# A change to a kernel

A Trainium2 kernel in Tile for eight cores. Each change is traced through the code before it is run; then its result is given, and at the end why.

## The inputs

From the reference program:

~~~python
D_MODEL = 1024
BATCH = 1
SEQ = 512
DEPTH = 2
F32 = jnp.float32
CTX_LEN = 256
GRID_W = 64
BRANCH_WIDTH = D_MODEL // 2
N_BRANCH = 3
POOL_GROUPS = 4
POOL_WINDOWS = (2, 4, 8, 16)
POOL_WIDTH = BRANCH_WIDTH
POOL_GDIM = POOL_WIDTH // POOL_GROUPS
M_HEADS = 4
M_HDIM = BRANCH_WIDTH // M_HEADS
M_WIDTH = M_HEADS * M_HDIM
M_CHUNK = 128
A_HDIM = 64
A_Q_HEADS = BRANCH_WIDTH // A_HDIM
A_KV_HEADS = A_Q_HEADS // 4
A_GROUP = A_Q_HEADS // A_KV_HEADS
A_Q_WIDTH = A_Q_HEADS * A_HDIM
A_KV_WIDTH = A_KV_HEADS * A_HDIM
WINDOW = 128
A_BLOCK = 128
ROPE_BASE = 10000.0
ROPE_PAIRS = A_HDIM // 4
D_FF = ((8 * D_MODEL + 3 * 256 - 1) // (3 * 256)) * 256
SPLIT_SIZES = (POOL_WIDTH, M_WIDTH, M_WIDTH, M_WIDTH, M_WIDTH, 2 * M_HEADS, 2 * M_HEADS,
               A_Q_WIDTH, A_KV_WIDTH, A_KV_WIDTH, N_BRANCH * D_MODEL)
IN_WIDTH = sum(SPLIT_SIZES)
DN_ALPHA = (2 * DEPTH) ** 0.25
DN_BETA = (8 * DEPTH) ** -0.25
LN_EPS = 1e-5
_drawn_inputs = setup_float32
def setup_float32(seed: int = 0) -> dict:
    key = jax.random.key(0)
    ks = jax.random.split(key, 24)
    L = DEPTH
    def nrm(k, shape, s):
        return jax.random.normal(k, shape, F32) * s
    return {
        'x': nrm(ks[0], (BATCH, SEQ, D_MODEL), 1.0),
        'c': nrm(ks[1], (BATCH, D_MODEL), 1.0),
        'ctx': nrm(ks[2], (BATCH, CTX_LEN, D_MODEL), 1.0),
        'c_ctx': nrm(ks[3], (D_MODEL,), 1.0),
        'w_mod': nrm(ks[4], (L, D_MODEL, 6 * D_MODEL), 0.5 * D_MODEL ** -0.5),
        'b_mod': nrm(ks[5], (L, 6 * D_MODEL), 0.01),
        'w_in': nrm(ks[6], (L, D_MODEL, IN_WIDTH), D_MODEL ** -0.5),
        'pool_w': nrm(ks[7], (L, POOL_GROUPS, POOL_GDIM, POOL_GDIM), POOL_GDIM ** -0.5),
        'pool_scale': 1.0 + nrm(ks[8], (L, POOL_WIDTH), 0.02),
        'm_b_i': nrm(ks[9], (L, 2, M_HEADS), 0.1),
        'm_b_f': jnp.linspace(3.0, 6.0, M_HEADS, dtype=F32) + nrm(ks[10], (L, 2, M_HEADS), 0.1),
        'm_norm_w': 1.0 + nrm(ks[11], (L, M_WIDTH), 0.02),
        'attn_sink': nrm(ks[12], (L, A_KV_HEADS, A_GROUP), 0.5),
        'w_branch': nrm(ks[13], (L, N_BRANCH, BRANCH_WIDTH, D_MODEL), BRANCH_WIDTH ** -0.5),
        'w_out': nrm(ks[14], (L, D_MODEL, D_MODEL), DN_BETA * D_MODEL ** -0.5),
        'ln1_g': 1.0 + nrm(ks[15], (L, D_MODEL), 0.02),
        'ln1_b': nrm(ks[16], (L, D_MODEL), 0.02),
        'ln2_g': 1.0 + nrm(ks[17], (L, D_MODEL), 0.02),
        'ln2_b': nrm(ks[18], (L, D_MODEL), 0.02),
        'w_ffn_gate': nrm(ks[19], (L, D_MODEL, D_FF), D_MODEL ** -0.5),
        'w_ffn_up': nrm(ks[20], (L, D_MODEL, D_FF), D_MODEL ** -0.5),
        'w_ffn_down': nrm(ks[21], (L, D_FF, D_MODEL), DN_BETA * D_FF ** -0.5),
    }
def setup_float32(seed=0):
    import zlib
    import numpy as np
    out = dict(_drawn_inputs(seed))
    spreads = {}
    factors = {'ctx': 3.78,
     'c_ctx': 3.193,
     'b_mod': 8.0,
     'pool_scale': 37.85,
     'm_b_i': 25.349,
     'm_norm_w': 60.675,
     'attn_sink': 64.0}
    for name, (base, spread) in spreads.items():
        noise = np.random.default_rng([zlib.crc32(name.encode()), seed]).standard_normal(out[name].shape)
        drawn = base * np.exp(spread * noise) if base else spread * noise
        out[name] = __import__('jax').numpy.asarray(drawn.astype(out[name].dtype))
    for name, factor in factors.items():
        out[name] = (out[name] * factor).astype(out[name].dtype)
    return out
def setup_inputs():
    return {k: jnp.asarray(v).astype(jnp.bfloat16) for k, v in setup_float32(0).items()}
~~~

## The kernel

This version passes the check below. Parts that the changes do not touch are left out, as marked.

~~~python
import numpy as np
import ml_dtypes
import concourse.bass as bass
from concourse import mybir
CORES = ("core_a", "core_b", "hbm")
F32 = mybir.dt.float32
BF = mybir.dt.bfloat16
A = mybir.AluOpType
AF = mybir.ActivationFunctionType
ALPHA = 4.0 ** 0.25
EPS = 1e-5
GROUP = [list(range(8))]
# ... lines 13 to 24 left out
    return np.ascontiguousarray(np.asarray(a, dtype=np.float32).astype(ml_dtypes.bfloat16))
def _tables():
# ... lines 27 to 61 left out
    t["rope"] = _bf(np.concatenate([np.tile(cos, (2, 1)), np.tile(sin, (2, 1))], axis=1))
    bands = np.zeros((8, 128, 5 * 128))
# ... lines 64 to 77 left out
    mk = np.zeros((2, 128, 2 * (4 * 256 + 2 * 384)))
    selb = np.zeros((2, 38, 6 * 128))
    oneh = np.zeros((2, 128, 6 * 12))
    s6 = np.zeros((2, 38, 6))
    for par in range(2):
        qx = 256 * par + np.arange(256)
        qc = 128 * par + np.arange(128)
        o = 0
        for d in range(2):
            for b in range(6):
                if b < 4:
                    tt = 128 * b + i
                    ok = (tt[:, None] <= qx[None, :]) if d == 0 else (tt[:, None] >= qx[None, :])
                    mk[par, :, o:o + 256] = np.where(ok, 0.0, NEG)
                    o += 256
                else:
                    tt = 128 * (b - 4) + i
                    ok = (tt[:, None] <= qc[None, :]) if d == 0 else (tt[:, None] >= qc[None, :])
                    mk[par, :, o + 256:o + 384] = np.where(ok, 0.0, NEG)
                    o += 384
            for s in range(3):
# ... lines 99 to 103 left out
                selb[par, 32 * d + seq, (d * 3 + s) * 128:(d * 3 + s + 1) * 128] = 1.0
                oneh[par, :, (d * 3 + s) * 12 + 6 * d + seq] = 1.0
    t["mk"] = _bf(mk)
    t["selb"] = selb.astype(np.float32)
    t["oneh"] = oneh.astype(np.float32)
    return t
def kernel(tc, ins, outs):
    nc = tc.nc
    V, S, PE, G, SP = nc.vector, nc.scalar, nc.tensor, nc.gpsimd, nc.sync
# ... lines 113 to 115 left out
    ppar = PE.snap(ppid % 2)
    vpid = V.partition_id()
    with (
        tc.sbuf_pool(name="const", bufs=1) as cp,
# ... lines 120 to 130 stand in the diff
            h, c = divmod(c, d["nd"] // 2)
            return h * 4 + c * d["ng"] + g
        STR = {
            "x": dict(ng=2, tn=64, F=512, nd=4, T=512, ti=0, o=0),
# ... lines 135 to 139 left out
        def load_mod(l, c0, nb, tags):
# ... lines 141 to 143 left out
            for i, tag in enumerate(tags):
                w = ap_.tile([128, jn, nb * 128], BF, name=f"wmod{l}_{c0}_{i}", tag=tag)
                ws.append(w)
            b = wp.tile([1, nb * 128], BF, name=f"bmod{l}_{c0}", tag="bm4" if nb == 4 else "bm")
            return ws, b, src, l, c0, nb
        def fetch_mod(t):
            ws, b, src, l, c0, nb = t
            jn = 8 // len(ws)
            for i, w in enumerate(ws):
                hold(w)
                SP.dma_start(out=w[:], in_=src[:, i * jn:(i + 1) * jn, bass.ds(pid * (nb * 128) + c0, nb * 128)])
            SP.dma_start(out=b[:], in_=ins["b_mod"][l:l + 1, bass.ds(pid * (nb * 128) + c0, nb * 128)])
        HOLD = [None]
        def hold(t):
            if HOLD[0] is not None:
                v = t[0:1]
                while len(v.shape) > 2:
                    v = v[:, 0]
                V.tensor_copy(v[:, 0:1], HOLD[0])
        xin = {}
        def load_x(s, nm, eng):
            d = STR[s]
            t = ap_.tile([128, d["F"]], BF, name=f"xin{s}", tag=f"xb{s}")
            for g in range(d["ng"]):
                eng.dma_start(out=t[g * d["tn"]:(g + 1) * d["tn"], :], in_=ins[nm][0][:, g * d["F"]:(g + 1) * d["F"]])
            xin[s] = t
        av = cp.tile([128, 256], F32, name="av")
        cbf = cp.tile([128, 576], BF, name="cbf")
        load_x("x", "x", S)
        S.dma_start(out=av[:], in_=tb["av"][:, :])
        wmA = load_mod(0, 0, 2, ["bigA"])
        fetch_mod(wmA)
        load_x("c", "ctx", G)
        S.dma_start(out=cbf[:], in_=tb["cbf"][:, :])
        IDB, SWAP, MPREV, MNEXT, SEL = (cbf[:, 0:128], cbf[:, 128:256], cbf[:, 256:384], cbf[:, 384:512], cbf[:, 512:576])
        cf = cp.tile([128, 5 * 128 + 76], F32, name="cf")
        IDF, JF, TRIF, TRIB, ONES = (cf[:, i * 128:(i + 1) * 128] for i in range(5))
        I38, PM = cf[0:38, 640:678], cf[0:38, 678:716]
        STR["x"]["AV"], STR["c"]["AV"] = av[:, 0:128], av[:, 128:256]
        def win_parts(l):
# ... lines 184 to 186 left out
            def part(nm, pieces):
                t = wp.tile([128, 8, sum(n for _, n in pieces)], BF, name=f"{nm}_{l}", tag=nm)
# ... lines 189 to 193 left out
                w[nm] = t
            def first():
                part("wA", [(pid * 64, 64), (kv * 64 + 3216, 64), (h * 128 + 1536, 128), (slice(2560, 2576), 16)])
                b16 = wp.tile([128, 16], BF, name=f"b16{l}")
                SP.dma_start(out=b16[:, 0:8], in_=ins["m_b_i"][l].flatten().unsqueeze(0).to_broadcast([128, 8]))
                SP.dma_start(out=b16[:, 8:16], in_=ins["m_b_f"][l].flatten().unsqueeze(0).to_broadcast([128, 8]))
                w["b16"] = b16
                nsk = wp.tile([1, 1], BF, name=f"nsk{l}")
                SP.dma_start(out=nsk[:], in_=ins["attn_sink"][l].flatten().unsqueeze(0)[:, bass.ds(pid, 1)])
                w["sink"] = nsk
                part("wQK", [(pid * 64 + 2576, 64), (kv * 64 + 3088, 64)])
            def second():
                part("wK", [(h * 128 + 1024, 128)])
                part("wQO", [(h * 128 + 512, 128), (h * 128 + 2048, 128)])
            def third():
# ... lines 209 to 215 stand in the diff
                ("selb", [38, 768], F32, tb["selb"][bass.ds(pid % 2, 1), :, :].rearrange("o p f -> (o p) f")),
# ... lines 217 to 222 stand in the diff
        def load_mid(l, w):
            wb = ins["w_branch"][l]
            def ld(nm, shape, src, rows=slice(0, 128)):
                t = wp.tile(shape, BF, name=f"{nm}_{l}", tag=nm)
                hold(t[rows])
                SP.dma_start(out=t[rows], in_=src)
                w[nm] = t
# ... lines 230 to 239 left out
        def load_ln(l, w):
            for nm in ("ln1_g", "ln1_b", "ln2_g", "ln2_b"):
                for s in ("x", "c") if l == 0 else ("x",):
                    d = STR[s]
                    t = wp.tile([128, d["F"]], BF, name=f"{nm}{s}_{l}", tag=nm + s)
                    hold(t)
                    for g in range(d["ng"]):
                        SP.dma_start(out=t[g * d["tn"]:(g + 1) * d["tn"], :], in_=ins[nm][l:l + 1, g * d["F"]:(g + 1) * d["F"]].to_broadcast([d["tn"], d["F"]]))
                    w[nm + s] = t
        def prep_mid(l, w, after):
            sc4f = wp.tile([128, 8], F32, name=f"sc4f_{l}", tag="sc4f")
            V.tensor_copy(sc4f[0:1, 0:1], after)
            V.tensor_copy(sc4f[:], w["sc4"][:])
            w1s = wp.tile([128, 4, 128], BF, name=f"w1s_{l}", tag="w1s")
            w0s = wp.tile([128, 4, 128], BF, name=f"w0s_{l}", tag="w0s")
# ... lines 255 to 268 stand in the diff
                S.copy(w0p[:, hf * 4:hf * 4 + 4, :], q[:].rearrange("p (r c) -> p r c", r=4))
            w["w0p"], w["w1s"] = w0p, w1s
        def load_ffn(l, w):
            g = wp.tile([128, 8, 352], BF, name=f"wg_{l}", tag="wg")
# ... lines 273 to 283 left out
        apad = cp.tile([128, 2, 38], F32, name="apad")
        G.memset(apad[:], 0.0)
        zz12 = cp.tile([128, 6], F32, name="zz12")
        G.memset(zz12[:], 0.0)
        zz = cp.tile([38, 128], F32, name="zz")
        G.memset(zz[:], 0.0)
        negM = cp.tile([38, 128], F32, name="negM")
        G.memset(negM[:], 0.0)
        mhalf = cp.tile([128, 1], F32, name="mhalf")
# ... lines 293 to 300 stand in the diff
        V.tensor_copy(dum[:, 14:15], dum[:, bass.ds(vpid, 1)])
        S.activation(dum[:, 13:14], dum[:, 12:13], AF.Tanh)
        c2t = sp_.tile([128, 16], F32, name="c2t")
        S.activation(c2t[:], c2[:].rearrange("p j t -> p (j t)"), AF.Tanh, scale=0.5)
        c2s = cp.tile([128, 8, 2], BF, name="c2s")
        c2u = sp_.tile([128, 16], F32, name="c2u")
        V.scalar_tensor_tensor(c2u[:], c2t[:], 1.0, c2[:].rearrange("p j t -> p (j t)"), A.add, A.mult)
        V.tensor_scalar(c2s[:].rearrange("p j t -> p (j t)"), c2u[:], 0.5, None, A.mult)
        def exchange(o, i, pat, kind="repeat"):
            with tc.collective(replica_groups=GROUP, shared_outs=[o], sems=1) as cc:
                (recv,) = cc.sems
                inc = cc.remote_dma_broadcast_einops(o, i, remote_sem=recv, **{kind: pat})
                cc.wait_inc(recv, inc, acquire=[o])
# ... lines 314 to 320 stand in the diff
                PE.matmul(p[:, b * 2:b * 2 + 2], lhsT=bmod[:, b * 128:(b + 1) * 128], rhs=ones2[:, 0:2], start=False, stop=True)
            mine = cp.tile([128, 2 * nb], F32, name=f"modmine{nm}")
            V.tensor_copy(mine[:], p[:, 0:2 * nb])
            ma = cp.tile([128, 8, 2 * nb], F32, name=f"modall{nm}")
            exchange(ma[:], mine[:], "R p f -> S p R f")
            return ma[:].rearrange("p r (b t) -> p (r b) t", b=nb)
        def mod_scale(mv):
            V.tensor_scalar(mv, mv, 1.0, None, A.add)
            return mv
        def mod_gate(l, nm, view, base):
            g = cp.tile([128, 2], F32, name=f"{nm}_{l}")
            V.tensor_scalar(g[:], view[:, bass.ds(vpid + base, 1), :].rearrange("p o t -> p (o t)"), 0.5, None, A.mult)
            return g
        def pow_rstd(r):
            G.tensor_tensor(r, r, mhalf[0:r.shape[0], :], A.pow)
        def stats(src, d):
# ... lines 337 to 340 left out
            V.scalar_tensor_tensor(mv[:, 1:2], mv[:, 0:1], mv[:, 0:1], mv[:, 1:2], A.mult, A.add)
            p = ps((128, 2))
# ... lines 343 to 346 left out
            V.scalar_tensor_tensor(r[:], s2[:, 0:1], s2[:, 0:1], s2[:, 1:2], A.mult, A.subtract)
            V.tensor_scalar(r[:], r[:], -1.0, EPS, A.mult, A.add)
            pow_rstd(r[:])
            return s2[:, 0:1], r[:]
        def ln_norm(s, src):
            d = STR[s]
            mu, r = stats(src[:], d)
            xn = ap_.tile([128, d["F"]], BF, name="xn", tag=f"xb{s}")
            V.tensor_scalar(xn[:], src[:], mu, r, A.subtract, A.mult)
            nh = d["nd"] // 2
            pT = []
            for h in range(2):
                p = ps((128, 256), BF)
# ... lines 360 to 363 left out
        def modulate(s, pT, sc, sh):
# ... lines 365 to 367 left out
            for h in range(2):
                m = ap_.tile([128, 4, tn], BF, name="hmine", tag=f"hm{h}{s}")
                for c in range(nh):
                    for g in range(d["ng"]):
# ... lines 372 to 374 left out
                        if h == 0:
                            V.tensor_scalar(m[:, c * d["ng"] + g, :], src, a, b, A.mult, A.add)
                        else:
                            S.activation(m[:, c * d["ng"] + g, :], src, AF.Identity, scale=a, bias=b)
                mine.append(m)
            return mine
        def gather_h(mines, name):
            outs_, ins_, res = [], [], {}
            for s, mine in mines.items():
                d = STR[s]
                hT = ap_.tile([128, 8, d["T"]], BF, name=f"h{s}{name}", tag=f"h{s}")
# ... lines 386 to 390 left out
            with tc.collective(replica_groups=GROUP, shared_outs=outs_, sems=1) as cc:
                (recv,) = cc.sems
                inc = 0
                for o_, i_ in zip(outs_, ins_):
                    inc += cc.remote_dma_broadcast_einops(o_, i_, remote_sem=recv, repeat="R p k t -> S p k R t")
                cc.wait_inc(recv, inc, acquire=outs_)
            return res
        def mod_gather(s, pT, sc, sh, name):
            return gather_h({s: modulate(s, pT, sc, sh)}, name)[s]
        WP0, WP1 = win_parts(0), win_parts(1)
        W = [WP0[0], WP1[0]]
        WP0[1]()
        mA = modulation(0, wmA, 2, "0a")
# ... lines 404 to 407 left out
        for s in ("x", "c"):
            xres[s] = ap_.tile([128, STR[s]["F"]], F32, name="xres", tag=f"xres{s}", bufs=2)
            V.tensor_copy(xres[s][:], xin[s][:])
            pT0[s] = ln_norm(s, xres[s])
        hT = gather_h({s: modulate(s, pT0[s], sc1, mA[:, 0:8, :]) for s in ("x", "c")}, "a")
        HOLD[0] = hT["c"][0:1, 0, 0:1]
# ... lines 414 to 425 stand in the diff
            streams = ("x",) if last else ("x", "c")
            NQ = 256 if last else 384
            nslot = 2 if last else 3
            def xr(k):
# ... lines 430 to 437 stand in the diff
            fill = []
            tg = ap_.tile([128, 3, 768], F32, name="tg", tag="tg")
            oT = ap_.tile([128, 384], F32, name="oT")
# ... lines 441 to 455 stand in the diff
                    for k in range(8):
# ... lines 457 to 463 stand in the diff
                    fill.pop(0)()
            pvv = ap_.tile([128, 6, 257], BF, name="pvv")
            G.memset(pvv[:, :, 256:257], 1.0)
            gt = ap_.tile([128, 12, 8], F32, name="gt")
            b16v = w["b16"][:].rearrange("p (t d h) -> p d t h", t=2, d=2)
            for b in range(6):
                p = ps((128, 512))
# ... lines 471 to 473 left out
                S.copy(pvv[:, b, 0:256], p[:, 0:256])
# ... lines 475 to 478 left out
                V.tensor_tensor(
                    gt[:, f:bb + 1:bb - f, :].rearrange("p d (t h) -> p d t h", t=2),
                    p[:, 256:272].rearrange("p (t d h) -> p d t h", t=2, d=2),
                    b16v, A.add)
            gs = sp_.tile([128, 12, 2], F32, name="gs")
# ... lines 484 to 509 stand in the diff
            PE.matmul(bp[:, 0:6], lhsT=TRIF, rhs=lf[:, 0:6], start=False, stop=False, skip_group_check=True)
            PE.matmul(bp[:, 6:12], lhsT=TRIB, rhs=lf[:, 6:12], start=False, stop=False, skip_group_check=True)
            PE.matmul(bpv[:, :, 1:6], lhsT=ONES, rhs=lfp[:, :, 0:5], start=False, stop=True, skip_group_check=True)
            Bc = sp_.tile([128, 12], F32, name="Bc")
# ... lines 514 to 534 stand in the diff
            pre = sp_.tile([38, 1], F32, name="pre")
            V.reduce_max(pre[:], pmx[:], axis=mybir.AxisListType.X)
# ... lines 537 to 575 stand in the diff
                        if j > 0:
                            srcs.append((j - 1, 3))
                        if j < nb - 1:
                            srcs.append((j + 1, 4))
                        for i, (sb, bi) in enumerate(srcs):
                            PE.matmul(p[:, j * 128:(j + 1) * 128], lhsT=pvv[:, tb0 + sb, 0:64], rhs=bands[:, bi * 128:(bi + 1) * 128], start=i == 0, stop=i == len(srcs) - 1)
                    S.copy(ubA[0:64, o:o + nb * 128], p[:, 0:nb * 128])
                return go
            fill.append(pool_fill(0, 4, 0))
            if not last:
# ... lines 586 to 590 left out
            ablk = [(0, j, True) for j in range(4)] + ([] if last else [(512, j, False) for j in range(2)])
            st_ = {}
            def a1(i):
                o, j, isx = ablk[i]
                sp2 = psB.tile([128, 641], F32, name="sp2")
                q = qkr[0:64, o + j * 128:o + (j + 1) * 128]
                PE.matmul(sp2[:, 0:256], lhsT=q, rhs=kk[:, 512:768], start=True, stop=True)
                kbs = [4, 5]
                n = 256
                if isx:
                    for kb in (j - 1, j, j + 1):
                        if kb < 0 or kb > 3:
                            continue
                        PE.matmul(sp2[:, n:n + 128], lhsT=q, rhs=kk[:, kb * 128:(kb + 1) * 128], start=True, stop=kb == j)
                        if kb != j:
                            PE.matmul(sp2[:, n:n + 128], lhsT=IDB, rhs=MPREV if kb < j else MNEXT, start=False, stop=True)
                        kbs.append(kb)
                        n += 128
                PE.matmul(sp2[:, n:n + 1], lhsT=ones2[:], rhs=snk8[:], start=True, stop=True)
                mx = sp_.tile([128, 1], F32, name="mx")
                V.reduce_max(mx[:], sp2[:, 0:n + 1], axis=mybir.AxisListType.X)
                nm = sp_.tile([128, 1], F32, name="nm")
                V.tensor_scalar(nm[:], mx[:], -0.125, None, A.mult)
                P = sp_.tile([128, 641], BF, name="P")
                rs = sp_.tile([128, 1], F32, name="rs", bufs=4)
                S.activation(P[:, 0:n + 1], sp2[:, 0:n + 1], AF.Exp, bias=nm[:], scale=0.125, accum_out=rs[:])
                V.reciprocal(rs[:], rs[:])
                st_[i] = [P, kbs, n, rs]
            def a2(i):
                P, kbs, n, rs = st_[i]
                tp = ps((128, 640), BF)
                for c in range(n // 128):
                    PE.transpose(tp[:, c * 128:(c + 1) * 128], P[:, c * 128:(c + 1) * 128], IDB)
                PT = sp_.tile([128, 640], BF, name="PT")
                S.copy(PT[:, 0:n], tp[:, 0:n])
                st_[i].append(PT)
            def a3(i):
                P, kbs, n, rs, PT = st_[i]
                avp = ps((128, 64))
                for c in range(n // 128):
                    PE.matmul(avp[:, 0:64], lhsT=PT[:, c * 128:(c + 1) * 128], rhs=pvv[:, kbs[c], 64:128], start=c == 0, stop=c == n // 128 - 1)
                osb = sp_.tile([128, 64], BF, name="osb")
                V.tensor_scalar(osb[:], avp[:, 0:64], rs[:], None, A.mult)
                st_[i].append(osb)
            def a4(i):
                o, j, isx = ablk[i]
                osb = st_[i][-1]
                op = ps((128, 128))
                PE.matmul(op[64:128, :], lhsT=osb[:], rhs=IDB, start=True, stop=True)
                V.tensor_copy(ubA[64:128, o + j * 128:o + (j + 1) * 128], op[64:128, :])
# ... lines 641 to 645 left out
            def m1(b, eng):
                wq = 256 if (b < 4 or last) else 384
                s = ps((128, 384))
                PE.matmul(s[:, 0:wq], lhsT=kT[:, b * 128:(b + 1) * 128], rhs=qT[:, 0:wq], start=True, stop=True)
                if b >= 4 and last:
                    tm = XD
                else:
                    tm = sp_.tile([128, 2, 384], F32, name="tm", tag="tm")
                    eng.tensor_tensor(tm[:, :, 0:wq], XD[:, :, 0:wq], mkv[:, :, offm[b]:offm[b] + wq], A.add)
                E = sp_.tile([128, 2, 384], BF, name="E", tag="E")
                for d in range(2):
                    if b < 4:
                        seq = 2 + b if d == 0 else 5 - b
                    else:
                        seq = b - 4 if d == 0 else 1 - (b - 4)
                    S.activation(E[:, d, 0:wq], tm[:, d, 0:wq], AF.Exp, bias=apad[:, d, 32 * d + seq:32 * d + seq + 1])
                V.scalar_tensor_tensor(PX[:, b, :, 0:wq], s[:, 0:wq].unsqueeze(1).to_broadcast([128, 2, wq]), SC_, E[:, :, 0:wq], A.mult, A.mult)
            R_ = {}
            def ro1():
                hp = psB.tile([128, 2, 512], F32, name="hp", tag="sp2")
                for sl in range(nslot):
                    blks = [4, 5, 0, 1, 2, 3] if sl < 2 else [4, 5]
                    for d in range(2):
                        j = sl * 2 + d
                        o = hp[:, j // nslot, (j % nslot) * 129:(j % nslot) * 129 + 129]
                        for i, b in enumerate(blks):
                            PE.matmul(o, lhsT=PX[:, b, d, sl * 128:(sl + 1) * 128], rhs=pvv[:, b, 128:257], start=i == 0, stop=i == len(blks) - 1)
                nq = sp_.tile([128, 6], F32, name="nq")
                nq3 = nq[:, 0:2 * nslot].rearrange("p (b j) -> p b j", b=2)
                V.tensor_copy(nq3, hp[:, :, 128:129 + (nslot - 1) * 129:129])
                dn = sp_.tile([128, 6], F32, name="dn")
                nv, dv = nq[:, 0:2 * nslot], dn[:, 0:2 * nslot]
                V.scalar_tensor_tensor(dv, nv, -1.0, nv, A.mult, A.max)
                dsv = dv.rearrange("p (s d) -> p s d", d=2)
                V.tensor_tensor(dsv, dsv, em6[:].rearrange("p (d s) -> p s d", d=2)[:, 0:nslot, :], A.max)
                V.reciprocal(dv, dv)
                hf3 = sp_.tile([128, 3, 128], F32, name="hf3", tag="tm")
                hs3 = sp_.tile([128, 3, 128], F32, name="hs3", tag="tm")
                mvs = sp_.tile([128, 3, 2], F32, name="hmv")
                for sl in range(nslot):
                    j = sl * 2
                    S.activation(hf3[:, sl, :], hp[:, j // nslot, (j % nslot) * 129:(j % nslot) * 129 + 128], AF.Copy, scale=dn[:, j:j + 1])
                for sl in range(nslot):
                    j = sl * 2 + 1
                    V.scalar_tensor_tensor(hs3[:, sl, :], hp[:, j // nslot, (j % nslot) * 129:(j % nslot) * 129 + 128], dn[:, j:j + 1], hf3[:, sl, :], A.mult, A.add)
                    st = sp_.tile([128, 6], F32, name="hst")
                    V.bn_stats(st[:], hs3[:, sl, :])
                    V.bn_aggr(mvs[:, sl, :], st[:])
                R_["v"] = (hs3, mvs)
            def ro2():
                hs3, mvs = R_["v"]
                rst = sp_.tile([128, 3], F32, name="hrst")
                V.tensor_scalar(rst[:, 0:nslot], mvs[:, 0:nslot, 1], EPS, None, A.add)
                G.tensor_tensor(rst[:, 0:nslot], rst[:, 0:nslot], mhalf[:].to_broadcast([128, nslot]), A.pow)
                tpo = ps((128, 384), BF)
                for sl in range(nslot):
                    hn = sp_.tile([128, 128], BF, name="hn", bufs=3)
                    V.tensor_scalar(hn[:], hs3[:, sl, :], mvs[:, sl, 0:1], rst[:, sl:sl + 1], A.subtract, A.mult)
                    PE.transpose(tpo[:, sl * 128:(sl + 1) * 128], hn[:], IDB)
# ... lines 705 to 749 stand in the diff
                a4(5)
                exchange(UA[:, :, 512:768], ubA[:, 512:768], "R p f -> S p R f")
            while fill:
# ... lines 753 to 763 stand in the diff
            g2 = mod_gate(l, "g2", mB, 24)
            sc2 = mod_scale(mB[:, 16:24, :])
            sh2 = mB[:, 8:16, :]
            Y = {}
# ... lines 768 to 779 stand in the diff
                pb.append(p)
                y01 = ap_.tile([128, 2, 512], F32, name="y01", tag="rr")
                y2 = ap_.tile([128, 512], F32, name="y2", tag="XD")
                y3 = sp_.tile([128, 512], F32, name="y3", tag="tm")
                for i, gi in enumerate((0, 2, 1)):
                    yo = y01[:, i, 0:n] if i < 2 else y2[:, 0:n]
                    V.scalar_tensor_tensor(yo, tg[:, gi, o:o + n], 1.0, pb[i][:, 0:n], A.add, A.mult)
                    if i == 1:
                        G.tensor_tensor(y3[:, 0:n], y01[:, 0, 0:n], y01[:, 1, 0:n], A.add)
                yb = ap_.tile([128, n], BF, name="yb", tag=f"xb{s}")
                V.tensor_tensor(yb[:], y3[:, 0:n], y2[:, 0:n], A.add)
                Yt = ap_.tile([128, 8, n], BF, name="Y", tag="bigB" if s == "x" else "UM")
                exchange(Yt[:], yb[:], "R p f -> S p R f")
                Y[s] = Yt
            def send(s, sb):
                d = STR[s]
                rc = ap_.tile([128, 8, d["tn"]], BF, name="rc", tag=f"rc{s}")
                exchange(rc[:], sb[:], "R p S t -> S p R t", "rearrange")
                return rc
            def col_out(s, steps, o, n, sb, gcol):
                p = ps()
# ... lines 801 to 803 left out
                V.tensor_scalar(sb[:, o // tn:(o + n) // tn, :], p[:, 0:n].rearrange("p (s t) -> p s t", t=tn), gcol[:, gi:gi + 1], None, A.mult)
            def post_norm(s, rc, xprev, gn, bn, out_dt):
                d = STR[s]
                tn, F = d["tn"], d["F"]
                p = ps()
# ... lines 809 to 811 left out
                rt = ap_.tile([128, 2, F], F32, name="r", tag="rr" if s == "x" else "rrc")
                r, t = rt[:, 0, :], rt[:, 1, :]
                V.scalar_tensor_tensor(r, xprev[:], ALPHA, p[:, 0:F], A.mult, A.add)
                mu, rs = stats(r, d)
                V.scalar_tensor_tensor(t, r, mu, gn[:], A.subtract, A.mult)
                if out_dt == F32:
                    xo = ap_.tile([128, F], F32, name="xres", tag=f"xres{s}", bufs=2)
                else:
                    xo = ap_.tile([128, F], BF, name="xo", tag="xb" + s)
                V.scalar_tensor_tensor(xo[:], t, rs, bn[:], A.mult, A.add)
                return xo
            rc, x1, h2 = {}, {}, {}
            for s in streams:
                d = STR[s]
                sb = ap_.tile([128, 8, d["tn"]], BF, name="sb", tag=f"sb{s}")
                col_out(s, [(w["wo"][:, r, :], Y[s][:, r, :]) for r in range(8)], 0, d["T"], sb, g1)
                rc[s] = send(s, sb)
            for s in streams:
                x1[s] = post_norm(s, rc[s], xres[s], w["ln1_g" + s], w["ln1_b" + s], F32)
# ... lines 831 to 838 stand in the diff
            for ci, (s, o) in enumerate(chunks):
                hsrc = h2[s]
                n = 256
                hid = ap_.tile([128, 3, n], BF, name=f"hid{ci}", tag=("qkr", "XD", "kT")[ci])
# ... lines 843 to 849 stand in the diff
                        PE.matmul(pu[0:cs, 0:n], lhsT=w["u"][:, k, b * 128:b * 128 + cs], rhs=hsrc[:, slot(s, k), o:o + n], start=k == 0, stop=k == 7)
                    th = sp_.tile([128, 512], F32, name="th", tag="tm")
                    S.activation(th[0:cs, 0:n], pg[0:cs, 0:n], AF.Tanh, scale=0.5)
                    s1 = sp_.tile([128, 256], F32, name="s1", tag="E")
                    V.scalar_tensor_tensor(s1[0:cs, 0:n], th[0:cs, 0:n], 1.0, pg[0:cs, 0:n], A.add, A.mult)
                    V.tensor_tensor(hid[0:cs, b, :], s1[0:cs, 0:n], pu[0:cs, 0:n], A.mult)
                HX = ap_.tile([128, 8, 3, n], BF, name=f"HX{ci}", tag=("bigA", "bigB", "bigC")[ci])
                exchange(HX[:], hid[:], "R p b t -> S p R b t")
                HXs.append(HX)
            sb = {s: ap_.tile([128, 8, STR[s]["tn"]], BF, name="sb", tag=f"sb{s}") for s in streams}
# ... lines 860 to 865 left out
            for s in streams:
                xo[s] = post_norm(s, rc[s], x1[s], w["ln2_g" + s], w["ln2_b" + s], BF if last else F32)
                if not last:
# ... lines 869 to 872 left out
            if not last:
                HOLD[0] = hT["c"][0:1, 0, 0:1]
                load_ffn(1, W[1])
                load_mid(1, W[1])
                load_ln(1, W[1])
            else:
                og = ap_.tile([128, 8, 512], BF, name="og", tag="bigA")
                exchange(og[:], xo["x"][:], "R p f -> S p R f")
                for hf in range(2):
                    (SP if hf else S).dma_start(out=outs[0][0].rearrange("(r p) f -> p r f", r=8)[:, :, hf * 512:(hf + 1) * 512], in_=og[hf * 64:(hf + 1) * 64, :, :])
~~~

## The check

Each version is built for the chip and then run in the instruction-level simulator with its race detector on. The run must end, and the outputs must be finite and agree with the reference within bounds. A version can fail by a data race, a semaphore race, a deadlock, NaN or inf, wrong values, a read of memory that it has not written, or a refusal by the build. The simulator fills memory that was never written with NaN and refuses most reads of bytes that still belong to an earlier tile. Tile gives a tile its slot at its first write; tiles of one tag take their slots in the order in which the code first writes them, while other ready work may be reordered; a deadlock over slots is found when the kernel is built. The race detector takes semaphore waits and drains, with what follows from them, as order. Queue order serves between TensorE's matmuls and transposes, except in the row-tile case below; on another engine it does not order a compute instruction's write after an earlier compute instruction's read, whatever the distance. It also counts as data races, when nothing orders them, two engines on one PSUM bank and 32-partition quadrant, reads included; two matmuls from different row tiles of one tiling mode into one bank and quadrant; and two Pool instructions in which different Q7 cores both read or both write the same 16 partitions, the cores being counted from each operand's start partition. A wait on an engine's compute instruction covers its earlier compute instructions. Most reads of SBUF or PSUM bytes last written under another tensor's name are refused, padding included.

## Change 1, to the kernel above

~~~diff
--- before.py
+++ after.py
@@ -120,11 +120,16 @@
         tc.sbuf_pool(name="wts", bufs=1) as wp,
         tc.sbuf_pool(name="act", bufs=1) as ap_,
         tc.sbuf_pool(name="sm", bufs=2) as sp_,
-        tc.psum_pool(name="psA", bufs=4) as psA,
+        tc.psum_pool(name="psA", bufs=3) as psA,
+        tc.psum_pool(name="psF", bufs=1) as psF,
         tc.psum_pool(name="psB", bufs=2) as psB,
     ):
         def ps(shape=(128, 512), dt=F32):
             return psA.tile(list(shape), dt, name="ps", tag="ps")
+        def pf(shape=(128, 512), dt=F32):
+            return psF.tile(list(shape), dt, name="pf", tag="pf")
+        def p2b(shape=(128, 512), dt=F32):
+            return psB.tile(list(shape), dt, name="p2b", tag="sp2")
         def slot(s, k):
             d = STR[s]
             g, c = divmod(k, d["nd"])
@@ -209,7 +214,7 @@
                 part("wG", [(pid * 128 + 3344 + i * 1024, 128) for i in range(3)])
             return w, first, second, third
         T_ = {}
-        def load_tables():
+        def load_tables(names):
             for nm, shape, dt, src in (
                 ("rope", [128, 1024], BF, tb["rope"][:, :]),
                 ("bands", [128, 640], BF, tb["bands"][bass.ds(pid, 1), :, :].rearrange("o p f -> (o p) f")),
@@ -217,6 +222,8 @@
                 ("oneh", [128, 72], F32, tb["oneh"][bass.ds(pid % 2, 1), :, :].rearrange("o p f -> (o p) f")),
                 ("mk", [128, 2 * 1792], BF, tb["mk"][bass.ds(pid % 2, 1), :, :].rearrange("o p f -> (o p) f")),
             ):
+                if nm not in names:
+                    continue
                 T_[nm] = cp.tile(shape, dt, name=nm)
                 hold(T_[nm])
                 SP.dma_start(out=T_[nm][:], in_=src)
@@ -255,14 +262,14 @@
             for g in range(4):
                 V.tensor_scalar(w1s[:, g, :], w["w1"][:, g, :], sc4f[:, 4 + g:5 + g], 0.5, A.mult, A.mult)
                 V.tensor_scalar(w0s[:, g, :], w["w0r"][:, g, :], sc4f[:, g:g + 1], None, A.mult)
-            pT = ps((128, 512), BF)
+            pT = pf((128, 512), BF)
             for g in range(4):
                 PE.transpose(pT[:, g * 128:(g + 1) * 128], w["pw"][:, g, :], IDB)
             pwT = wp.tile([128, 512], BF, name=f"pwT_{l}", tag="pwT")
             S.copy(pwT[:], pT[:, 0:512])
             w0p = wp.tile([64, 8, 128], BF, name=f"w0p_{l}", tag="w0p")
             for hf in range(2):
-                q = ps((64, 512))
+                q = pf((64, 512))
                 for r in range(4):
                     rr = hf * 4 + r
                     PE.matmul(q[:, r * 128:(r + 1) * 128], lhsT=pwT[:, rr * 64:(rr + 1) * 64], rhs=w0s[:, rr // 2, :], start=True, stop=True)
@@ -293,8 +300,6 @@
         G.memset(mhalf[:], -0.5)
         ones2 = cp.tile([1, 128], BF, name="ones2")
         G.memset(ones2[:], 1.0)
-        ebase = cp.tile([128, 12], F32, name="ebase")
-        G.memset(ebase[:], float(np.e))
         dum = cp.tile([1, 16], BF, name="dum")
         G.memset(dum[:], 0.0)
         V.tensor_copy(dum[:, 15:16], dum[:, bass.ds(vpid // 2, 1)])
@@ -314,7 +319,7 @@
         def modulation(l, wb, nb, nm):
             ws, bmod = wb[0], wb[1]
             jn = 8 // len(ws)
-            p = ps((128, 2 * nb))
+            p = pf((128, 2 * nb))
             for b in range(nb):
                 for j in range(8):
                     PE.matmul(p[:, b * 2:b * 2 + 2], lhsT=ws[j // jn][:, j % jn, b * 128:(b + 1) * 128], rhs=c2s[:, j, :], start=j == 0, stop=False)
@@ -414,12 +419,14 @@
         hold(cf)
         SP.dma_start(out=cf[:], in_=tb["cf"][:, :])
         WP0[2]()
-        load_tables()
+        load_tables(("rope",))
         WP0[3]()
+        load_tables(("selb", "oneh", "mk", "bands"))
         load_mid(0, W[0])
         wmB = load_mod(0, 2048, 4, ["bigB"])
         fetch_mod(wmB)
         load_ffn(0, W[0])
+        load_ln(0, W[0])
         for l in range(2):
             last = l == 1
             w = W[l]
@@ -430,8 +437,8 @@
                 return hT["x"][:, slot("x", k), :]
             def cr(k):
                 return hT["c"][:, slot("c", k), :]
-            def proj(wt, c0, rhs_fn, n):
-                p = ps((128, 512))
+            def proj(wt, c0, rhs_fn, n, alloc=ps):
+                p = alloc((128, 512))
                 for k in range(8):
                     PE.matmul(p[:, 0:n], lhsT=wt[:, k, c0:c0 + 128], rhs=rhs_fn(k), start=k == 0, stop=k == 7)
                 return p
@@ -441,15 +448,15 @@
             def gate_fill(i, s):
                 def go():
                     o, n = STR[s]["o"], STR[s]["T"]
-                    p = proj(w["wG"], i * 128, xr if s == "x" else cr, n)
+                    p = proj(w["wG"], i * 128, xr if s == "x" else cr, n, pf)
                     S.activation(tg[:, i, o:o + n], p[:, 0:n], AF.Tanh, scale=0.5)
                 return go
             def qx(k):
                 return hT["x"][:, slot("x", k), bass.ds(ppar * 256, 256)]
             def qc(k):
                 return hT["c"][:, slot("c", k), bass.ds(ppar * 128, 128)]
-            def q_proj(c0):
-                p = ps((128, 512))
+            def q_proj(c0, alloc=ps):
+                p = alloc((128, 512))
                 for k in range(8):
                     PE.matmul(p[:, 0:256], lhsT=w["wQO"][:, k, c0:c0 + 128], rhs=qx(k), start=k == 0, stop=k == 7)
                 if not last:
@@ -457,7 +464,7 @@
                         PE.matmul(p[:, 256:384], lhsT=w["wQO"][:, k, c0:c0 + 128], rhs=qc(k), start=k == 0, stop=k == 7)
                 return p
             def o_fill():
-                p = q_proj(128)
+                p = q_proj(128, pf)
                 S.activation(oT[:, 0:NQ], p[:, 0:NQ], AF.Tanh, scale=0.5)
             def filler():
                 if fill:
@@ -484,26 +491,16 @@
             V.tensor_copy(gs[:], gt[:].rearrange("p s (t h) -> p s t h", t=2)[:, :, :, bass.ds(vpid // 2, 1)].rearrange("p s t o -> p s (t o)"))
             ab = sp_.tile([128, 12], F32, name="ab")
             V.scalar_tensor_tensor(ab[:], gs[:, :, 1], -1.0, gs[:, :, 1], A.mult, A.min)
-            S.activation(dum[:, 0:1], ones2[:, 0:1], AF.Ln)
             ex = sp_.tile([128, 12], F32, name="ex")
-            G.tensor_tensor(ex[:], ebase[:], ab[:], A.pow)
+            S.activation(ex[:], ab[:], AF.Exp)
             lg = sp_.tile([128, 12], F32, name="lg")
             S.activation(lg[:], ex[:], AF.Ln, bias=1.0)
             S.activation(dum[:, 1:2], lg[0:1, 0:1], AF.Exp)
             lf = sp_.tile([128, 12], F32, name="lf")
             V.scalar_tensor_tensor(lf[:], gs[:, :, 1], 0.0, lg[:], A.min, A.subtract)
-            qk = ap_.tile([128, 512], BF, name="qk", tag="qk")
-            qkr = ap_.tile([128, 768], BF, name="qkr", tag="qkr")
-            px = proj(w["wQK"], 0, xr, 512)
-            S.copy(qk[:], px[:])
-            pc = proj(w["wQK"], 0, cr, 256)
-            S.copy(qkr[:, 512:768], pc[:, 0:256])
-            bp = ps((128, 12))
+            bp = p2b((128, 12))
             bpv = bp[:, 0:12].rearrange("p (d s) -> p d s", d=2)
             PE.matmul(bp[:, 0:12], lhsT=ONES, rhs=apad[:, 0, 8:20], start=True, stop=False, skip_group_check=True)
-            kT = ap_.tile([128, 768], BF, name="kT", tag="kT")
-            p = proj(w["wK"], 0, xr, 512)
-            S.copy(kT[:, 0:512], p[:, 0:512])
             lfp = sp_.tile([128, 2, 6], F32, name="lfp")
             for d in range(2):
                 V.tensor_tensor_scan(lfp[:, d, :], lf[:, d * 6:d * 6 + 6], zz12[:, 0:6], 0.0, A.add, A.add)
@@ -514,21 +511,14 @@
             V.tensor_copy(Bc[:], bp[:, 0:12])
             V.tensor_tensor(apad[:, 0, 0:6], gs[:, 0:6, 0], Bc[:, 0:6], A.subtract)
             V.tensor_tensor(apad[:, 1, 32:38], gs[:, 6:12, 0], Bc[:, 6:12], A.subtract)
-            sw = ps((128, 512))
-            PE.matmul(sw[:], lhsT=SWAP, rhs=qk[:], start=True, stop=True)
-            rp = ps((38, 128))
+            rp = p2b((38, 128))
             PE.matmul(rp[:], lhsT=apad[:, 0, :], rhs=IDF, start=True, stop=False)
             PE.matmul(rp[:], lhsT=apad[:, 1, :], rhs=JF, start=False, stop=True)
             msc = sp_.tile([38, 128], F32, name="msc")
             V.tensor_tensor_scan(msc[:], rp[:], zz[:], 0.0, A.max, A.max)
             dg = sp_.tile([38, 38], F32, name="dg")
             V.tensor_scalar(dg[:], I38, msc[:, 127:128], None, A.mult)
-            r12 = ap_.tile([128, 2, 512], F32, name="r12", tag="rr")
-            r1, r2 = r12[:, 0, :], r12[:, 1, :]
-            V.tensor_tensor(r1, px[:], T_["rope"][:, 0:512], A.mult)
-            V.tensor_tensor(r2, sw[:], T_["rope"][:, 512:1024], A.mult)
-            G.tensor_tensor(qkr[:, 0:512], r1, r2, A.add)
-            pp = ps((38, 38))
+            pp = p2b((38, 38))
             PE.matmul(pp[:], lhsT=ONES[0:38, 0:38], rhs=dg[:], start=True, stop=True)
             pmx = sp_.tile([38, 38], F32, name="pmx")
             V.tensor_tensor(pmx[:], pp[:], PM, A.mult)
@@ -537,39 +527,57 @@
             V.tensor_scalar(negM[0:6, :], msc[0:6, :], pre[0:6, :], -1.0, A.max, A.mult)
             V.tensor_scalar(negM[32:38, :], msc[32:38, ::-1], pre[32:38, :], -1.0, A.max, A.mult)
             XD = ap_.tile([128, 2, 384], F32, name="XD", tag="XD")
+            xp = p2b((128, 2, 512))
             for d in range(2):
-                xp = ps((128, 384))
                 for s in range(nslot):
-                    PE.matmul(xp[:, s * 128:(s + 1) * 128], lhsT=T_["selb"][:, (d * 3 + s) * 128:(d * 3 + s + 1) * 128], rhs=negM[:], start=True, stop=True)
-                V.tensor_copy(XD[:, d, 0:nslot * 128], xp[:, 0:nslot * 128])
+                    PE.matmul(xp[:, d, s * 128:(s + 1) * 128], lhsT=T_["selb"][:, (d * 3 + s) * 128:(d * 3 + s + 1) * 128], rhs=negM[:], start=True, stop=True)
+            V.tensor_copy(XD[:, :, 0:nslot * 128], xp[:, :, 0:nslot * 128])
+            qk = ap_.tile([128, 512], BF, name="qk", tag="qk")
+            qkr = ap_.tile([128, 768], BF, name="qkr", tag="qkr")
+            px = proj(w["wQK"], 0, xr, 512)
+            S.copy(qk[:], px[:])
+            pc = proj(w["wQK"], 0, cr, 256)
+            S.copy(qkr[:, 512:768], pc[:, 0:256])
+            sw = ps((128, 512))
+            PE.matmul(sw[:], lhsT=SWAP, rhs=qk[:], start=True, stop=True)
+            r12 = ap_.tile([128, 2, 512], F32, name="r12", tag="rr")
+            r1, r2 = r12[:, 0, :], r12[:, 1, :]
+            V.tensor_tensor(r1, px[:], T_["rope"][:, 0:512], A.mult)
+            V.tensor_tensor(r2, sw[:], T_["rope"][:, 512:1024], A.mult)
+            G.tensor_tensor(qkr[:, 0:512], r1, r2, A.add)
+            kT = ap_.tile([128, 768], BF, name="kT", tag="kT")
             p = proj(w["wK"], 0, cr, 256)
             S.copy(kT[:, 512:768], p[:, 0:256])
             p = q_proj(0)
             qT = ap_.tile([128, 384], BF, name="qT")
             S.copy(qT[:, 0:NQ], p[:, 0:NQ])
+            p = proj(w["wK"], 0, xr, 512)
+            S.copy(kT[:, 0:512], p[:, 0:512])
             kk = ap_.tile([64, 768], BF, name="kk")
             for o, n in ((512, 256), (0, 512)):
                 p = ps((64, 512))
                 PE.matmul(p[:, 0:n], lhsT=SEL, rhs=qkr[:, o:o + n], start=True, stop=True)
                 S.copy(kk[:, o:o + n], p[:, 0:n])
-            mcp = ps((128, 38))
-            PE.matmul(mcp[:], lhsT=negM[:], rhs=I38, start=True, stop=True)
-            em = sp_.tile([128, 12], F32, name="em")
-            V.tensor_tensor(em[:, 0:6], mcp[:, 0:6], Bc[:, 0:6], A.subtract)
-            V.tensor_tensor(em[:, 6:12], mcp[:, 32:38], Bc[:, 6:12], A.subtract)
-            emo = sp_.tile([128, 6, 12], F32, name="emo")
-            G.tensor_tensor(emo[:], em[:].unsqueeze(1).to_broadcast([128, 6, 12]), T_["oneh"][:].rearrange("p (a b) -> p a b", a=6), A.mult)
-            em6s = sp_.tile([128, 6], F32, name="em6s")
-            V.reduce_sum(em6s[:], emo[:], axis=mybir.AxisListType.X)
-            em6 = sp_.tile([128, 6], F32, name="em6")
-            S.activation(em6[:], em6s[:], AF.Exp)
             snk8 = sp_.tile([1, 1], BF, name="snk8")
             V.tensor_scalar(snk8[:], w["sink"][:], 8.0, None, A.mult)
+            def em_rows():
+                mcp = ps((128, 38))
+                PE.matmul(mcp[:], lhsT=negM[:], rhs=I38, start=True, stop=True)
+                em = sp_.tile([128, 12], F32, name="em")
+                V.tensor_tensor(em[:, 0:6], mcp[:, 0:6], Bc[:, 0:6], A.subtract)
+                V.tensor_tensor(em[:, 6:12], mcp[:, 32:38], Bc[:, 6:12], A.subtract)
+                emo = sp_.tile([128, 6, 12], F32, name="emo")
+                G.tensor_tensor(emo[:], em[:].unsqueeze(1).to_broadcast([128, 6, 12]), T_["oneh"][:].rearrange("p (a b) -> p a b", a=6), A.mult)
+                em6s = sp_.tile([128, 6], F32, name="em6s")
+                V.reduce_sum(em6s[:], emo[:], axis=mybir.AxisListType.X)
+                em6 = sp_.tile([128, 6], F32, name="em6")
+                S.activation(em6[:], em6s[:], AF.Exp)
+                return em6
             ubA = ap_.tile([128, 768], BF, name="ubA", tag="ubA")
             ubM = ap_.tile([128, 384], BF, name="ubM", tag="ubM")
             def pool_fill(o, nb, tb0):
                 def go():
-                    p = ps((64, 512))
+                    p = pf((64, 512))
                     bands = T_["bands"]
                     for j in range(nb):
                         srcs = [(j, 0 if j == 0 else (2 if j == nb - 1 else 1))]
@@ -705,45 +713,44 @@
                 V.scalar_tensor_tensor(ubM[:, 0:NQ], oT[:, 0:NQ], 1.0, tpo[:, 0:NQ], A.add, A.mult)
             UA = ap_.tile([128, 8, 768], BF, name="UA", tag="bigA")
             UM = ap_.tile([128, 8, 384], BF, name="UM", tag="UM")
+            a1(0)
             m1(4, V)
-            a1(0)
+            a1(1)
             m1(5, G)
-            filler()
+            a2(0)
             m1(0, V)
-            a1(1)
-            a2(0)
-            m1(1, G)
-            filler()
-            a3(0)
-            m1(2, V)
             a2(1)
             a1(2)
+            a3(0)
+            m1(1, G)
+            a1(3)
+            a3(1)
+            a4(0)
+            m1(2, V)
+            a2(2)
+            a4(1)
             m1(3, G)
+            a2(3)
+            a3(2)
+            em6 = em_rows()
+            a4(2)
+            a3(3)
+            ro1()
+            a4(3)
             filler()
-            a4(0)
-            a3(1)
-            a2(2)
-            a1(3)
-            ro1()
+            if l == 0:
+                mB = modulation(0, wmB, 4, "0b")
+            exchange(UA[:, :, 0:512], ubA[:, 0:512], "R p f -> S p R f")
             filler()
-            a4(1)
-            a3(2)
-            a2(3)
-            filler()
-            a4(2)
+            if not last:
+                filler()
             ro2()
             exchange(UM[:, :, 0:NQ], ubM[:, 0:NQ], "R p f -> S p R f")
-            a3(3)
-            filler()
-            a4(3)
-            exchange(UA[:, :, 0:512], ubA[:, 0:512], "R p f -> S p R f")
             if not last:
                 a1(4)
-                filler()
                 a1(5)
                 a2(4)
                 a2(5)
-                filler()
                 a3(4)
                 a3(5)
                 a4(4)
@@ -753,11 +760,9 @@
                 filler()
             prep_mid(l, w, PX[0:1, 1, 0, 0:1])
             if l == 0:
-                mB = modulation(0, wmB, 4, "0b")
                 HOLD[0] = None
-                for f in WP1[1:]:
+                for f in WP1[1:3]:
                     f()
-                load_ln(0, w)
             else:
                 mB = mod1[:, 16:48, :]
             g1 = mod_gate(l, "g1", mB, 0)
@@ -768,12 +773,12 @@
             for s in streams:
                 o, n = STR[s]["o"], STR[s]["T"]
                 pb = []
-                p, p2 = ps(), ps()
+                p, p2 = ps(), p2b()
                 for r in range(8):
                     PE.matmul(p[:, 0:n], lhsT=w["w0p"][:, r, :], rhs=UA[0:64, r, o:o + n], start=r == 0, stop=r == 7)
                     PE.matmul(p2[:, 0:n], lhsT=w["w2"][64:128, r, :], rhs=UA[64:128, r, o:o + n], start=r == 0, stop=r == 7)
                 pb += [p, p2]
-                p = ps()
+                p = pf()
                 for h in range(4):
                     mo = 0 if s == "x" else 256
                     PE.matmul(p[:, 0:n], lhsT=w["w1s"][:, h, :], rhs=UM[:, 2 * h:2 * h + 2, mo:mo + n // 2], start=h == 0, stop=h == 3)
@@ -831,8 +836,9 @@
                 h2[s] = mod_gather(s, ln_norm(s, x1[s]), sc2, sh2, "b")
             if l == 0:
                 wm1 = load_mod(1, 0, 6, ["UM", "PX"])
-                HOLD[0] = h2["x"][0:1, 0, 0:1]
+                HOLD[0] = h2["c"][0:1, 0, 0:1]
                 fetch_mod(wm1)
+                WP1[3]()
                 mod1 = modulation(1, wm1, 6, "1")
             chunks = [("x", 0), ("x", 256)] + ([] if last else [("c", 0)])
             HXs = []
@@ -843,7 +849,7 @@
                 G.memset(hid[96:128, 2, :], 0.0)
                 for b in range(3):
                     cs = 128 if b < 2 else 96
-                    pg, pu = ps(), ps()
+                    pg, pu = ps(), p2b()
                     for k in range(8):
                         PE.matmul(pg[0:cs, 0:n], lhsT=w["g"][:, k, b * 128:b * 128 + cs], rhs=hsrc[:, slot(s, k), o:o + n], start=k == 0, stop=k == 7)
                     for k in range(8):
~~~

### Trace

1. Diff, in order.
 - Pools: `psA` 4→3, new `psF` bufs 1 (tag `pf`), helper `p2b` on `psB` tag `sp2`.
 - `load_tables(names)`: a filter; two calls around `WP0[3]()`.
 - `prep_mid`: `pT` and `q` move to `pf`.
 - `ebase` is removed.
 - `modulation`: `p` moves to `pf`.
 - `load_ln(0, W[0])` moves to before the layer loop, where `HOLD` is set.
 - `proj`, `q_proj`: `alloc` argument; fills use `pf`.
 - Gates: `A.pow` on Pool becomes `AF.Exp`; the dummy `Ln` goes; `bp`, `rp`, `pp`, `xp` go to `p2b`; one `xp` of `(128, 2, 512)`.
 - The q/k/rope block moves after `XD`; `em6` becomes `em_rows()`; `pool_fill` uses `pf`.
 - The m/a/ro schedule is reordered; `mB` moves into it.
 - `WP1[1:]`→`WP1[1:3]`, with `WP1[3]()` after `fetch_mod(wm1)`; `HOLD` becomes `h2["c"]`.
 - `p2`, `pu` go to `p2b`, the third branch tile to `pf`.

2. PSUM banks. `psA` 3 tiles of 2 KiB = 3 banks. `pf` is at most 512 fp32 = 1 bank. `sp2` is max(641 fp32, 2·512 fp32) = 2 banks, times 2 = 4. The sum is 8, exactly the eight banks that the Trainium skill gives under PSUM. `p2b` passes `tag="sp2"`, so it adds no slots. Fits.

3. SBUF. No new tag; `ebase` (48 bytes per partition) goes. The ln, wG and em tiles keep their tags. No growth.

4. Three `ps` slots: where are more than three live? `ln_norm` keeps two `ps` tiles per stream in `pT`, and the start runs it for x and c before `gather_h({s: modulate(...) ...})`. That makes four held tiles, plus the `(128, 2)` tile of `stats`. Trip: x stats slot 0; x h0 slot 1; x h1 slot 2; c stats slot 0 after release; c h0 slot 0; c h1 finds none free. Is that a slot deadlock?
 The first write of c h1 waits for x h0 or x h1. Their printed consumers are `V.tensor_scalar(m[...], src, a, b...)` and `S.activation(m[...], src, AF.Identity...)` in `modulate`, which come later in the code.
 Those need the x tiles, `mA` and fresh `hm0x`/`hm1x` slots, nothing of c h1. They run on Vector and Scalar, not behind the PE transposes, and ready work may pass a blocked instruction.
 `mA` must not need a later `ps` tile: its `p = pf((128, 2 * nb))` lies in another pool and its code precedes. So x modulation runs, a slot frees, c h1 follows. No cycle. The later `mod_gather` calls hold two tiles at a time. The first norm of layer 1 stands in lines left out.

5. Other `ps` peaks. `px`, `pc`, `sw`: three tiles, with `px` kept until `V.tensor_tensor(r1, px[:], ...)`. `sw` needs only `qk`, copied from `px`. The next tile, for `kT`, takes whichever is released; `pc` goes after `S.copy(qkr[:, 512:768]...)`. In the schedule each `s`, `tp`, `avp`, `op` is consumed by its own block. `ro2` needs one `tpo`. Never above three.

6. `pf`, one slot: does a holder wait on a later `pf` tile? Each fill writes and is evacuated at once by `S.activation` or `S.copy`; `modulation` evacuates by `V.tensor_copy(mine[:], p[:, 0:2 * nb])`; `prep_mid` copies `pT` before `q` and each `q` before the next. In the branch sums the pf tile of x is read by the `scalar_tensor_tensor` for x before that of c. Mod 0b needs `wmB` in `bigB`, whose fetch precedes the loop; the later user `Y["x"]` comes after its matmuls. Closed.

7. `sp2` order: `bp`, `rp`, `pp`, `xp`, `sp2` 0 to 3, `hp`, in layer 0 `sp2` 4 and 5, then `p2`, `pu`. `bp` ends at `V.tensor_copy(Bc[:], bp[:, 0:12])`, `rp` at the scan, `pp` at `pmx`, `xp` at the `XD` copy. Each precedes the tile two later.

8. `xp`: outputs at `d*512 + s*128`, at most 384 columns in a bank, so no matmul crosses a bank. Each is a lone start/stop group on its own columns, so a later `start` clearing the bank's bits loses nothing. The read is `xp[:, :, 0:nslot * 128]`: 384 columns in layer 0, 256 in layer 1, exactly those written. `XD` is read only to `wq`, 384 or 256. No unwritten byte.

9. `AF.Exp` of `ab`: `ab` = min(-f, f) ≤ 0, so `ex` lies in (0, 1] and `Ln(ex + 1)` is finite: the same function as e to the power `ab`. The Trainium skill says on ScalarE that a function outside the active table set gives wrong results, but also that the compiler puts a load before every activation that needs one. So the removed dummy is only a preload; nothing reads `dum[:, 0:1]` for its Ln value.

10. Row tiles. `w0p` (partitions 0:64) writes `p`; `w2` (64:128) writes `p2`. The warning about different row tiles in one bank and quadrant applies if the two share a bank. `p` is in `psA`, `p2` in `psB`: different banks. A reuse by another row tile follows a Vector evacuation.

11. Reordered attention, slots at bufs 2. P: P0, P1, `a2(0)`, `a2(1)`, P2 (P0 free), P3, `a2(2)`, `a2(3)`. PT: PT2 comes after `a3(0)`, PT3 after `a3(1)`. osb: osb2 in `a3(2)` follows `a4(0)`; osb3 follows `a4(1)`. `rs` has 4; rs4 comes after `a3(0)`. `st_` holds four entries at each `a2`, five at each `a3`, and `[-1]` is `osb` at `a4`. `tm`: six m1 tiles in turn (layer 1 uses `XD` for blocks 4 and 5), then `hf3`, `hs3`; all drain. Good.

12. Is `em6` bound when `ro1` reads it? `em6 = em_rows()` stands before `ro1()` in the body, and the closure sees that name. Inside, `mcp` reads `negM` after both written row ranges and the memset zeros; the `Bc` sp_ tile is still that layer's. Good.

13. Is `oT` written before `ro2`, and the pool rows before their exchanges? The first `filler()` is `pool_fill(0, 4, 0)`, writing `ubA[0:64, 0:512]`; `a4(0..3)` write 64:128. So `exchange(UA[:, :, 0:512]...)` has every byte. Then one filler, plus one more if not last. The appended items are left out after `if not last:`. The natural content, the context pool then `o_fill` then gates, gives `o_fill` before `ro2` in both layers: trip 2 in the last layer, trip 3 otherwise. The count of calls differing by exactly the context pool fits this, but the lines are unseen.

14. `mB` moved: all eight cores run the same exchange order; `mB` is bound before `mod_gate(l, "g1", mB, 0)`, and the layer 1 branch still sets it from `mod1`. UA's first write now precedes UM's; separate tags.

15. Loads. `load_ln(0, ...)` now passes through `hold`: one element at row 0, then DMAs over `ng*tn` partitions; both are tracked by tile. The source `hT["c"]` exists. All five tables are named across the two calls, before any `T_` use. `WP1[1:3]` is first and second; the third, `wG`, comes after `while fill` has emitted every layer 0 gate, and before layer 1.

16. `HOLD = h2["c"]`: set only for l == 0, where streams include c. `wm1` takes `UM` and `PX`; `Y["c"]` in `UM` is read by `col_out`, which precedes `h2["c"]`. The holds precede the next write to tag `hc`. No loop.

17. Weighing. Nothing found fails. The riskiest new access is the fourth live norm tile on three slots (step 4), closed by `modulate` for x needing only x tiles and `mA`, itself on `pf`. The unseen fill order (step 13) is the remaining doubt. Forecast: it passes.

Verdict before the run: it passes the check (chance of passing: 80 in 100).

### Result

The version passed the check.

## Why change 1 passed

A near version read memory that it had not written, or went out of bounds:

~~~text
concourse.bass_interp.WorkerFailure: Worker process crashed during simulation: 2 (exit code 1), 3 (exit code 1), 4 (exit code 1), 5 (exit code 1), 6 (exit code 1), 7 (exit code 1)
Worker 2 raised RuntimeError: Attempt to read data for sbuf tensor oT_383 (id: 76) accessed memory that's uninitialized
(The other workers' errors are in this exception's `raised`, and on stderr.)
~~~

From that version to this one:

~~~diff
--- before.py
+++ after.py
@@ -738,7 +738,11 @@
             ro1()
             a4(3)
+            filler()
             if l == 0:
                 mB = modulation(0, wmB, 4, "0b")
             exchange(UA[:, :, 0:512], ubA[:, 0:512], "R p f -> S p R f")
+            filler()
+            if not last:
+                filler()
             ro2()
             exchange(UM[:, :, 0:NQ], ubM[:, 0:NQ], "R p f -> S p R f")
~~~

The place where it could most easily have broken is the reordered schedule. `ro2` reads `oT[:, 0:NQ]`, and the printed writer is `S.activation(oT[:, 0:NQ], p[:, 0:NQ], AF.Tanh, scale=0.5)` inside `o_fill`, which is emitted only when a `filler()` call reaches it in `fill`.

The near version has no `filler()` between `a4(3)` and `ro2()`, and the new schedule prints none earlier either. `o_fill` was then left to `while fill:`, after the read. Its message names `oT_383` as uninitialized.

The passing version adds one call after `a4(3)`, one after the first exchange, and one more under `if not last:`. That is three calls in layer 0 and two in layer 1. The order of the later entries is left out; the pass fits `o_fill` coming third and second.

The first call also runs `pool_fill(0, 4, 0)`, which fills `ubA[0:64, 0:512]` before `exchange(UA[:, :, 0:512], ubA[:, 0:512], ...)`. In the near version that read too preceded its filler in program order; its run names only `oT`.

The three-slot `psA` holds because x's `modulate` needs no later `ps` tile, so its two norm tiles can drain.

On a chip. No chip run of this version is shown, and a pass in the simulator leaves that open.

The trace in hindsight. Step 13 decided it: it asked whether `oT` is written before `ro2` and counted the calls, two or three. It rested on left-out `fill` entries and said so; the result settles that doubt. Step 17 ranked the norm tiles first and the fill order second, while the near run shows the fill order was the place that broke. Step 4 also left layer 1's first norm unseen; the pass settles that it builds.

False in one detail: step 10, "A reuse by another row tile follows a Vector evacuation". In layer 0 `p2` follows an `a1` tile, whose last reader is `S.activation(P[:, 0:n + 1], sp2[:, 0:n + 1], ...)` on Scalar. The slot's release still orders `p2` after that read, so the conclusion stands.

To carry over. When a schedule that emits deferred closures is reordered, count the `filler()` calls before each reader of their outputs, separately for each layer, against the closure's place in the list.
